# A change to a kernel

A Trainium2 kernel in Tile. Each change is traced through the code before it is run; then its result is given, and at the end why.

## The inputs

From the reference program:

~~~python
D_MODEL = 1024
BATCH = 1
SEQ = 2048
DEPTH = 1
DEC_BATCH = 1
DEC_SEQ = 2048
PAST_LEN = 128
N_MEM = 256
HEAD_DIM = 64
D_HYENA = 512
D_CONF = 256
D_XATTN = 256
N_XHEADS = D_XATTN // HEAD_DIM
D_MIX = D_HYENA + D_CONF + D_XATTN
SHORT_K = 3
CONF_K = 31
FILT_BANDS = 16
FILT_EMB = 1 + 2 * FILT_BANDS
FILT_HIDDEN = 64
DECAY_TARGET = 1e-2
FAST_DECAY_PCT = 0.3
SLOW_DECAY_PCT = 1.5
EPS = 1e-6
P_HY_U = 3 * D_HYENA
P_HY_G = D_HYENA
P_CF_GLU = 2 * D_CONF
P_CF_G = D_CONF
P_XA_Q = D_XATTN
P_XA_G = D_XATTN
D_IN = P_HY_U + P_HY_G + P_CF_GLU + P_CF_G + P_XA_Q + P_XA_G
SPLITS = (P_HY_U,
          P_HY_U + P_HY_G,
          P_HY_U + P_HY_G + P_CF_GLU,
          P_HY_U + P_HY_G + P_CF_GLU + P_CF_G,
          P_HY_U + P_HY_G + P_CF_GLU + P_CF_G + P_XA_Q)
kernel_name = "hybrid_hyena_conformer_memattn_encoder"
_drawn_inputs = setup_inputs
def setup_inputs(seed: int = 0) -> dict:
    key = jax.random.key(seed)
    ks = iter(jax.random.split(key, 40))
    def nrm(shape, scale):
        return jax.random.normal(next(ks), shape, jnp.float32) * scale
    def gain(shape):
        return 1.0 + nrm(shape, 0.02)
    return {
        "x_prompt": nrm((BATCH, SEQ, D_MODEL), 1.0),
        "x_sample": nrm((DEC_BATCH, DEC_SEQ, D_MODEL), 1.0),
        "mem_prompt": nrm((BATCH, N_MEM, D_MODEL), 1.0),
        "mem_sample": nrm((DEC_BATCH, N_MEM, D_MODEL), 1.0),
        "norm_g": gain((DEPTH, D_MODEL)),
        "mem_norm_g": gain((DEPTH, D_MODEL)),
        "w_in": nrm((DEPTH, D_MODEL, D_IN), D_MODEL ** -0.5),
        "hy_short_w": nrm((DEPTH, SHORT_K, P_HY_U), SHORT_K ** -0.5),
        "hy_short_b": nrm((DEPTH, P_HY_U), 0.01),
        "hy_f_w1": nrm((DEPTH, FILT_EMB, FILT_HIDDEN), FILT_EMB ** -0.5),
        "hy_f_b1": nrm((DEPTH, FILT_HIDDEN), 0.1),
        "hy_f_fr1": 1.0 + nrm((DEPTH, FILT_HIDDEN), 0.05),
        "hy_f_w2": nrm((DEPTH, FILT_HIDDEN, FILT_HIDDEN), FILT_HIDDEN ** -0.5),
        "hy_f_b2": nrm((DEPTH, FILT_HIDDEN), 0.1),
        "hy_f_fr2": 1.0 + nrm((DEPTH, FILT_HIDDEN), 0.05),
        "hy_f_w3": nrm((DEPTH, FILT_HIDDEN, FILT_HIDDEN), FILT_HIDDEN ** -0.5),
        "hy_f_b3": nrm((DEPTH, FILT_HIDDEN), 0.1),
        "hy_f_fr3": 1.0 + nrm((DEPTH, FILT_HIDDEN), 0.05),
        "hy_f_w4": nrm((DEPTH, FILT_HIDDEN, 2 * D_HYENA), 0.03 * FILT_HIDDEN ** -0.5),
        "hy_skip": nrm((DEPTH, D_HYENA), 0.1),
        "cf_dw_w": nrm((DEPTH, CONF_K, D_CONF), CONF_K ** -0.5),
        "cf_dw_b": nrm((DEPTH, D_CONF), 0.01),
        "cf_ln_g": gain((DEPTH, D_CONF)),
        "cf_ln_b": nrm((DEPTH, D_CONF), 0.01),
        "xa_w_kv": nrm((DEPTH, D_MODEL, 2 * D_XATTN), D_MODEL ** -0.5),
        "w_out": nrm((DEPTH, D_MIX, D_MODEL), D_MIX ** -0.5),
        "final_g": gain((D_MODEL,)),
    }
def setup_inputs(seed=0):
    import zlib
    import numpy as np
    out = dict(_drawn_inputs(seed))
    spreads = {}
    factors = {'norm_g': 8.0,
     'mem_norm_g': 64.0,
     'hy_short_b': 25.333,
     'hy_f_b1': 3.551,
     'hy_f_fr1': 8.0,
     'hy_f_fr2': 8.0,
     'hy_f_fr3': 8.0,
     'cf_dw_b': 64.0,
     'cf_ln_g': 64.0,
     'cf_ln_b': 64.0,
     'final_g': 7.837}
    for name, (base, spread) in spreads.items():
        noise = np.random.default_rng([zlib.crc32(name.encode()), seed]).standard_normal(out[name].shape)
        drawn = base * np.exp(spread * noise) if base else spread * noise
        out[name] = __import__('jax').numpy.asarray(drawn.astype(out[name].dtype))
    for name, factor in factors.items():
        out[name] = (out[name] * factor).astype(out[name].dtype)
    return out
~~~

## The kernel

This version passes the check below. Parts that the changes do not touch are left out, as marked.

~~~python
import math
from collections import deque
from contextlib import ExitStack
import numpy as np
import concourse.bass as bass
import concourse.tile as tile
from concourse import mybir
from concourse._compat import with_exitstack
F32 = mybir.dt.float32
F32R = mybir.dt.float32r
BF16 = mybir.dt.bfloat16
AF = mybir.ActivationFunctionType
ALU = mybir.AluOpType
AX = mybir.AxisListType
P = 128
L = 2048
D = 1024
KC = D // P
NB = 4
TB = 512
EPS = 1e-6
CK = 31
CH = CK // 2
MAGIC = 12582912.0
C1, C2, C3 = 6.28125, 0.0019350051879882812, 3.0199159819e-07
PI_SAFE = 3.1415925
COL_X0, COL_X1, COL_V, COL_ZH = 0, 512, 1024, 1536
COL_CV, COL_CG, COL_ZC, COL_Q, COL_ZX = 2048, 2304, 2560, 2816, 3072
def _tables():
# ... lines 30 to 33 left out
    bands = (f32(1e-4) * (f32(1) - step) + f32(15) * step).astype(f32)
    ang = ((f32(2.0 * math.pi / L) * bands)[None, :] * n[:, None]).astype(f32)
    z = np.concatenate([t[:, None], np.cos(ang), -np.sin(ang)], axis=1).astype(f32)
    lo, hi = math.log(1e-2) / 1.5, math.log(1e-2) / 0.3
    s = (np.arange(512, dtype=f32) / f32(511)).astype(f32)
    deltas = np.abs(f32(lo) * (f32(1) - s) + f32(hi) * s).astype(f32)
    n1 = np.arange(64)
    n2 = np.arange(64)
    m = 64 * n1[:, None] + n2[None, :]
    pos = np.where(m < L, m, (2 * L - m) % L)
    zt = np.zeros((66, 64, 32), f32)
# ... lines 45 to 47 left out
    k1 = np.arange(64)
    phi = 2 * np.pi * ((m[:32, :, None] * k1[None, None, :]) % 4096) / 4096
    c, sn = np.cos(phi), np.sin(phi)
    t1 = np.zeros((2, 2, 32, 32, 2, 2, 64))
# ... lines 52 to 55 left out
    t4 = np.zeros((2, 64, 64, 2, 32))
    ct, st = c.transpose(2, 1, 0) / 4096, sn.transpose(2, 1, 0) / 4096
    t4[0, :, :, 0], t4[1, :, :, 0] = ct, -st
    t4[0, :, :, 1], t4[1, :, :, 1] = st, ct
    kk = np.arange(32)
    ph = 2 * np.pi * ((m[:, :, None] * kk[None, None, :]) % 4096) / 4096
    tf = np.zeros((2, 64, 32, 2, 2, 32))
    for q in range(2):
        tf[q, :, :, q, 0], tf[q, :, :, q, 1] = np.cos(ph)[:, q::2], -np.sin(ph)[:, q::2]
        tf[q, :, :, q, 1, 0] = ((-1.0) ** n1)[:, None]
    psi = 2 * np.pi * ((n2[:, None] * n2[None, :]) % 64) / 64
    cp, sp = np.cos(psi), np.sin(psi)
    def s2(cc, ss):
        return np.block([[cc, -ss], [ss, cc]])
    def s3(cc, ss):
        return np.block([[cc, ss], [-ss, cc]])
    cpr, spr = cp[:, ::-1], sp[:, ::-1]
    kz = s2(cp, sp)
    kz[64:] = 0
    th = 2 * np.pi * n2[:, None] / 128
    kh = np.zeros((128, 128))
    kh[64:, :64] = np.cos(th) * cp - np.sin(th) * sp
    kh[64:, 64:] = -np.cos(th) * sp - np.sin(th) * cp
    stab = np.stack([s2(cp, sp), s2(cpr, spr), s3(cp.T, sp.T), s3(cpr.T, spr.T), kz, kh], axis=1)
    out = {
        "zt": zt.reshape(66, L), "negt": negt, "delta": np.tile(deltas[None], (128, 1)),
        "t1": t1.reshape(128, 32, 256), "t4": t4.reshape(128, 64, 64), "tf": tf.reshape(128, 32, 128),
        "stab": stab, "ident": np.eye(128),
    }
    return {k: np.ascontiguousarray(v, dtype=f32) for k, v in out.items()}
@with_exitstack
def kernel_body(ctx: ExitStack, tc: tile.TileContext, a: dict):
    nc = tc.nc
    LEAD, PF = 8, 0
    NBT, F5, F2, ML, LP, HB = 6, 2, 3, 0, 1, 4
    PS = bass.MemoryType.PSUM
    xs = (a["x_prompt"], a["x_sample"])
    mems = (a["mem_prompt"], a["mem_sample"])
    outs = (a["y0"], a["y1"])
    dram = ctx.enter_context(tc.tile_pool(name="dram", bufs=1, space=bass.MemoryType.DRAM))
    HD = [[dram.tile([P, L + 2 * CH], F32, name=f"hd{g}{c}") for c in range(2)] for g in range(2)]
    SZ = [[dram.tile([P, L], F32, name=f"sz{g}{c}") for c in range(2)] for g in range(2)]
    QS = [[dram.tile([2, 64, 2, L], F32R, name=f"qs{g}{c}") for c in range(2)] for g in range(2)]
    ZX = [[dram.tile([P, L], F32, name=f"zx{g}{c}") for c in range(2)] for g in range(2)]
    KB = [dram.tile([P, 2048], F32R, name=f"kb{g}") for g in range(2)]
    VT = [dram.tile([P, 1536], F32R, name=f"vt{g}") for g in range(2)]
    YN = [[dram.tile([P, L], F32, name=f"yn{g}{c}") for c in range(2)] for g in range(2)]
    UU = dram.tile([2, 4, P, L], F32, name="uu")
    GG = dram.tile([2, 4, P, L], F32, name="gg")
    XF = dram.tile([32, 129, 512], F32, name="xf")
    X1 = dram.tile([64, 129, 512], F32, name="x1d")
    AA = dram.tile([64, 129, 512], F32, name="aa")
    const = ctx.enter_context(tc.tile_pool(name="const", bufs=1))
    tiny = ctx.enter_context(tc.tile_pool(reuse_waits="tile", name="tiny", bufs=4))
    ident = const.tile([P, P], F32, name="ident")
    va = const.tile([P, 70], F32, name="va")
    vb = const.tile([P, 68], F32, name="vb")
    nc.gpsimd.dma_start(ident, a["ident"])
    nc.gpsimd.dma_start(va, a["va"])
    ones = const.tile([P, P], F32R, name="ones")
    one = const.tile([P, 1], F32, name="one")
    nc.gpsimd.memset(one, 1.0 / 256)
    nc.scalar.copy(ones, one.broadcast_to([P, P]))
    wf = const.tile([P, 384], F32, name="wf")
    dk = const.tile([P, TB + 32], F32, name="dk")
    eps = const.tile([P, 1], F32, name="eps")
    nc.gpsimd.memset(eps, EPS)
    mhalf = const.tile([P, 1], F32, name="mhalf")
    nc.gpsimd.memset(mhalf, -0.5)
    cnt = [0]
    def nm(s):
        cnt[0] += 1
        return f"{s}_{cnt[0]}"
    def psum(c, **tags):
        pools = {t: c.enter_context(tc.tile_pool(reuse_waits="tile", name=nm("ps" + t), bufs=b, space=PS)) for t, b in tags.items()}
        def mk(t):
            return lambda: pools[t].tile([P, TB], F32, tag=t, name=nm(t))
        return [mk(t) for t in tags]
    bgq, fq = deque(), deque()
    pace = {"block": 0, "credit": 0.0, "last": {id(bgq): -1, id(fq): -1}}
    def background(us):
        pace["block"] += 1
        pace["credit"] = min(pace["credit"], us) + us
        chained = set()
        while pace["credit"] > 0:
            for q in (fq, bgq):
                if not q:
                    continue
                cost, chain, fn = q[0]
                if chain and (id(q) in chained or pace["last"][id(q)] == pace["block"]):
                    continue
                if chain:
                    chained.add(id(q))
                q.popleft()
                fn()
                pace["last"][id(q)] = pace["block"]
                pace["credit"] -= cost
                break
            else:
                break
    def drain(q):
        while q:
            q.popleft()[2]()
    def chans(d, g, n):
        return d[g, :, :, n * 64:(n + 2) * 64].rearrange("k c m -> c k m")
    def load_u(q, u, n):
        for g in range(2):
            for i in range(2):
                q.dma_start(u[:, i, :, g, :], UU[g, :, :, (n + i) * 64:(n + i + 1) * 64].rearrange("k c t -> c k t"))
    def split(hi, lo, src, sub_eng=None):
        nc.scalar.copy(hi, src)
        (sub_eng or nc.gpsimd).tensor_tensor(lo, src, hi.bitcast(F32), op=ALU.subtract)
    def rstd_of(src, junk):
        ss = tiny.tile([P, 1], F32, tag="ss", name=nm("ss"))
        nc.scalar.activation(junk, src, AF.Square, accum_out=ss)
        nc.vector.tensor_scalar(ss, ss, 1.0 / D, EPS, op0=ALU.mult, op1=ALU.add)
        nc.gpsimd.tensor_tensor(ss, ss, mhalf, op=ALU.pow)
        return ss
    with ExitStack() as c1:
        pj, tr, ms = psum(c1, pj=2, tr=2, ms=4)
        xtp = c1.enter_context(tc.tile_pool(reuse_waits="tile", name="xtp", bufs=4))
        bigp = c1.enter_context(tc.tile_pool(reuse_waits="tile", name="bigp", bufs=3))
        wp = c1.enter_context(tc.tile_pool(reuse_waits="tile", name="wp", bufs=8))
        smp = c1.enter_context(tc.tile_pool(reuse_waits="tile", name="smp", bufs=6))
        bgp = c1.enter_context(tc.tile_pool(reuse_waits="tile", name="bgp", bufs=2))
        def big(n=2048, dt=F32):
            return bigp.tile([P, n], dt, tag="big", name=nm("big"))
        def sm(n=TB, dt=F32):
            return smp.tile([P, n], dt, tag="sm", name=nm("sm"))
        def bt(n=TB, dt=F32):
            return bgp.tile([P, n], dt, tag="bg", name=nm("bg"), bufs=NBT)
        def ft(n=TB):
            return bgp.tile([P, n], F32, tag=f"f{n}", name=nm("f"), bufs=F5 if n == TB else F2)
        def cf_background(g):
            def start(st, b, c):
                hb = bt(TB + 2 * CH)
                nc.sync.dma_start(hb, HD[g][c][:, b * TB:b * TB + TB + 2 * CH])
                acc = bt()
                nc.gpsimd.tensor_scalar(acc, hb[:, 0:TB], vb[:, c:c + 1], vb[:, 62 + c:63 + c],
                                        op0=ALU.mult, op1=ALU.add)
                st["h", c], st["a", c] = hb, acc
            def tap(st, c, k):
                nc.vector.scalar_tensor_tensor(
                    st["a", c], st["h", c][:, k:k + TB], vb[:, 2 * k + c:2 * k + c + 1], st["a", c],
                    op0=ALU.mult, op1=ALU.add)
            def halves(st, src, tmp):
                st["hi"], st["lo"] = bt(TB, F32R), bt(TB, F32R)
                nc.gpsimd.tensor_tensor(tmp, src[0], src[1], op=ALU.add)
                split(st["hi"], st["lo"], tmp)
            def mean(st):
                mp = ms()
                nc.tensor.matmul(mp, ones, st["hi"], start=True, stop=False)
                nc.tensor.matmul(mp, ones, st["lo"], start=False, stop=True)
                return mp
            def total(st):
                halves(st, [st["a", c] for c in range(2)], st["h", 0][:, 0:TB])
            def center(st):
                mp = mean(st)
                for c in range(2):
                    nc.vector.tensor_tensor(st["a", c], st["a", c], mp, op=ALU.subtract)
                for c in range(2):
                    st["q", c] = st["h", c][:, 0:TB]
                    nc.scalar.activation(st["q", c], st["a", c], AF.Square)
                halves(st, [st["q", c] for c in range(2)], st["q", 1])
            def var(st):
                vp = mean(st)
                nc.scalar.activation(st["q", 0], vp, AF.Sqrt, bias=eps)
                nc.vector.reciprocal(st["q", 0], st["q", 0])
                for c in range(2):
                    nc.gpsimd.tensor_tensor(st["a", c], st["a", c], st["q", 0], op=ALU.mult)
            def outp(st, b, c):
                z = st["q", 1 - c]
                nc.sync.dma_start(z, SZ[g][c][:, b * TB:(b + 1) * TB])
                acc = st["a", c]
                nc.scalar.activation(acc, acc, AF.Silu, bias=vb[:, 66 + c:67 + c], scale=vb[:, 64 + c:65 + c])
                nc.gpsimd.tensor_tensor(acc, acc, z, op=ALU.mult)
                nc.sync.dma_start(YN[g][c][:, b * TB:(b + 1) * TB], acc)
            for b in range(NB):
                st = {}
                bgq.append((0.0, False, lambda st=st, b=b: (start(st, b, 0), start(st, b, 1))))
                for k in range(1, CK):
                    for c in range(2):
                        bgq.append((0.9, False, lambda st=st, c=c, k=k: tap(st, c, k)))
                bgq.append((0.5, True, lambda st=st: total(st)))
                bgq.append((1.4, True, lambda st=st: center(st)))
                bgq.append((3.4, True, lambda st=st: var(st)))
                bgq.append((0.0, True, lambda st=st, b=b: (outp(st, b, 0), outp(st, b, 1))))
        def filter_background():
            fb = big(2048, F32R)
            w4h, w4l, h2h, h2l = (fb[:, i * TB:(i + 1) * TB] for i in range(4))
            def start():
                raw = ft()
                nc.sync.dma_start(raw, a["wf"][:, 384:896])
                split(w4h, w4l, raw)
                nc.sync.dma_start(wf, a["wf"][:, 0:384])
                nc.sync.dma_start(dk[:, 0:TB], a["delta"])
                nc.sync.dma_start(dk[:, TB:TB + 32], a["negt"])
                for t in (h2h, h2l):
                    nc.scalar.activation(t, dk[:, 0:TB], AF.Copy, scale=0.0)
            fw = (wf[0:66, 0:128], wf[:, 128:256], wf[:, 256:384])
            W = 256
            def mlp(st, b, ly):
                if ly == 0:
                    st["h"] = ft(W)
                    nc.sync.dma_start(st["h"][0:66, :], a["zt"][:, b * W:(b + 1) * W])
                h, rows = st["h"], 66 if ly == 0 else P
                ps = ms()
                nc.tensor.matmul(ps[:, 0:W], fw[ly], h[0:rows, :], start=True, stop=True)
                y = ft(W)
                nc.vector.tensor_scalar(y, ps[:, 0:W], va[:, 64 + 2 * ly:65 + 2 * ly], va[:, 65 + 2 * ly:66 + 2 * ly],
                                        op0=ALU.add, op1=ALU.mult)
                k = h
                nc.gpsimd.tensor_scalar(k, y, 1.0 / (2 * math.pi), MAGIC, op0=ALU.mult, op1=ALU.add)
                nc.gpsimd.tensor_scalar(k, k, -MAGIC, 1.0, op0=ALU.add, op1=ALU.mult)
                for cst in (C1, C2, C3):
                    nc.vector.scalar_tensor_tensor(y, k, -cst, y, op0=ALU.mult, op1=ALU.add)
                nc.gpsimd.tensor_scalar(y, y, PI_SAFE, -PI_SAFE, op0=ALU.min, op1=ALU.max)
                if ly < 2:
                    nc.scalar.activation(y, y, AF.Sin)
                    st["h"] = y
                else:
                    nc.scalar.activation(y, y, AF.Sin)
                    for q in range(2):
                        r = slice(q * 64, (q + 1) * 64)
                        hv = [t.rearrange("p (n j) -> p n j", j=64)[r, :, q * 32:(q + 1) * 32] for t in (h2h, h2l)]
                        split(hv[0], hv[1], y[r, :].rearrange("p (n j) -> p n j", n=8))
            tfs = {}
            def taps(b, n):
                n2p = b * 4 + n
                if n % 2 == 0:
                    tfs[n2p // 2] = ft(W)
                    nc.sync.dma_start(tfs[n2p // 2], a["tf"][:, n2p:n2p + 2, :].rearrange("p n k -> p (n k)"))
                pw, hs = ms(), slice(n * P, (n + 1) * P)
                nc.tensor.matmul(pw, h2h[:, hs], w4h, start=True, stop=False)
                nc.tensor.matmul(pw, h2h[:, hs], w4l, start=False, stop=False)
                nc.tensor.matmul(pw, h2l[:, hs], w4h, start=False, stop=True)
                fl = ft()
                nc.scalar.activation(fl, dk[:, 0:TB], AF.Exp, scale=dk[:, TB + n2p:TB + n2p + 1])
                nc.vector.tensor_tensor(fl, pw, fl, op=ALU.mult)
                if n2p == 0:
                    sk = ft()
                    nc.sync.dma_start(sk[0:1, 0:TB], a["hy_skip"])
                    nc.gpsimd.memset(fl[32:33, :], 0.0)
                    nc.vector.tensor_tensor(fl[0:1, :], fl[0:1, :], sk[0:1, 0:TB], op=ALU.add)
                tfs["fl", n2p] = fl
            def spec(b, n):
                n2p = b * 4 + n
                px, fl = ms(), tfs.pop(("fl", n2p))
                nc.tensor.matmul(px, tfs[n2p // 2][:, (n % 2) * P:(n % 2 + 1) * P], fl, start=True, stop=True)
                nc.scalar.copy(fl, px)
                nc.sync.dma_start(XF[n2p, 0:128, :], fl)
            fq.append((0.0, False, start))
            st = {}
            for ly in range(3):
                fq.append((2.6, True, lambda ly=ly: mlp(st, 0, ly)))
            for b in range(8):
                for n in range(4):
                    def step(b=b, n=n):
                        if b or n:
                            spec(b - (n == 0), (n - 1) % 4)
                        taps(b, n)
                        if b < 7 and n:
                            mlp(st, b + 1, n - 1)
                    fq.append((3.2 if b < 7 and n else 0.8, True, step))
            fq.append((0.0, True, lambda: spec(7, 3)))
        xt = {}
        def normed(xb, src, rows_, g0):
            sq, ss = [], tiny.tile([P, 2], F32, tag="ss2", name=nm("ss"))
            acc = tiny.tile([P, 4], F32, tag="ss4", name=nm("acc"))
            for j in range(4):
                sq.append(bt())
                nc.sync.dma_start(sq[j], rows_[j // 2 * P:(j // 2 + 1) * P, j % 2 * TB:(j % 2 + 1) * TB])
                nc.scalar.activation(sq[j], sq[j], AF.Square, accum_out=acc[:, j:j + 1])
            for k in range(0, KC, 4):
                nc.sync.dma_start(xb[:, k:k + 4, :], src[:, k:k + 4, :])
            nc.vector.tensor_tensor(ss, acc[:, 0:4:2], acc[:, 1:4:2], op=ALU.add)
            nc.vector.tensor_scalar(ss, ss, 1.0 / D / 65536, EPS / 65536, op0=ALU.mult, op1=ALU.add)
            nc.gpsimd.tensor_tensor(ss, ss, mhalf.broadcast_to([P, 2]), op=ALU.pow)
            r = ms()[:, 0:256]
            for t in range(2):
                dg = sq[0][:, t * P:(t + 1) * P]
                nc.vector.tensor_scalar(dg, ident, ss[:, t:t + 1], None, op0=ALU.mult)
                nc.tensor.matmul(r[:, t * P:(t + 1) * P], ones.bitcast(F32), dg, start=True, stop=True)
            for k in range(KC):
                nc.vector.scalar_tensor_tensor(xb[:, k, :], xb[:, k, :], va[:, g0 + k:g0 + k + 1], r,
                                               op0=ALU.mult, op1=ALU.mult)
        def load_x(g, tb, mid=None):
            xn = []
            for h in range(2):
                if h and mid:
                    mid()
                xn.append(big().rearrange("p (k t) -> p k t", k=KC))
                normed(xn[h], a["xt"][g, tb, h], xs[g][0, tb * TB + h * 256:tb * TB + (h + 1) * 256, :], 0)
            return xn
        def build_xt(tb, xn):
            xh = xtp.tile([P, KC, TB], F32R, tag="xh", name=nm("xh"))
            xl = xtp.tile([P, KC, TB], F32R, tag="xl", name=nm("xl"))
            for h in range(2):
                hs = slice(h * 256, (h + 1) * 256)
                for k in range(0, KC, 4):
                    ks = slice(k, k + 4)
                    nc.scalar.copy(xh[:, ks, hs], xn[h][:, ks, :])
                    (nc.gpsimd if k < LP else nc.vector).tensor_tensor(
                        xl[:, ks, hs], xn[h][:, ks, :], xh[:, ks, hs].bitcast(F32), op=ALU.subtract)
            xt[tb] = (xh, xl)
        def load_w(col, first=False):
            r = []
            for h in range(2):
                raw = sm()
                nc.sync.dma_start(raw, a["win"][col // P, :, h * 512:(h + 1) * 512])
                for q in range(2):
                    hi = wp.tile([P, 256], F32R, tag="whi", name=nm("whi"))
                    lo = wp.tile([P, 256], F32R, tag="wlo", name=nm("wlo"))
                    split(hi, lo, raw[:, q * 256:(q + 1) * 256], sub_eng=nc.vector if first and q else None)
                    r.append((hi, lo))
            return r
        def proj(w, tb, n=TB):
            ps = pj()
            xh, xl = xt[tb]
            for t0 in range(0, TB, n):
                ts_ = slice(t0, t0 + n)
                for k in range(KC):
                    hi, lo = (t[:, (k % 2) * P:(k % 2 + 1) * P] for t in w[k // 2])
                    nc.tensor.matmul(ps[:, ts_], hi, xh[:, k, ts_], start=k == 0, stop=False)
                    nc.tensor.matmul(ps[:, ts_], hi, xl[:, k, ts_], start=False, stop=False)
                    nc.tensor.matmul(ps[:, ts_], lo, xh[:, k, ts_], start=False, stop=k == KC - 1)
            return ps
        LAG = 64
        def hy_conv(st, ps, ch, tb, dst=None):
            pt = sm(578)
            if tb == 0:
                nc.gpsimd.memset(pt[:, 64:65], 0.0)
            else:
                nc.gpsimd.tensor_scalar(pt[:, 0:65], st["p"][:, 512:577], 1.0, 0.0, op0=ALU.mult, op1=ALU.add)
            nc.scalar.copy(pt[:, 65:577], ps)
            if tb == NB - 1:
                nc.gpsimd.memset(pt[:, 577:578], 0.0)
            st["p"] = pt
            o, e = (LAG if tb == 0 else 0), (512 + (LAG if tb == NB - 1 else 0))
            ct = sm(576)
            w = [va[:, 16 + 12 * k + ch:17 + 12 * k + ch] for k in range(3)]
            nc.scalar.activation(ct[:, o:e], pt[:, o + 1:e + 1], AF.Identity, bias=va[:, 52 + ch:53 + ch], scale=w[1])
            nc.vector.scalar_tensor_tensor(ct[:, o:e], pt[:, o:e], w[0], ct[:, o:e], op0=ALU.mult, op1=ALU.add)
            out = rows(ct[:, o:e]) if dst is None else scatter(dst, tb * TB - LAG + o, e - o)
            nc.vector.scalar_tensor_tensor(out, rows(pt[:, o + 2:e + 2]), w[2], rows(ct[:, o:e]),
                                           op0=ALU.mult, op1=ALU.add)
            return out, o, e
        def scatter(pm, tok, n):
            return pm.rearrange("p (b a) -> p a b", a=32)[:, tok // 64:(tok + n) // 64, :]
        def rows(ap):
            return ap.rearrange("p (a b) -> p a b", b=64)
        def perm_out(pm, dst, ch, g):
            nc.sync.dma_start(dst[g, ch], pm)
        def gate(u, tb, cv):
            out, o, e = cv
            v = scatter(u, tb * TB - LAG + o, e - o)
            nc.gpsimd.tensor_tensor(v, v, out, op=ALU.mult)
        def hy_u(g, i):
            st = {}
            def x1(tb, ps):
                if tb == 0:
                    st["u"] = big()
                hy_conv(st, ps, 4 + i, tb, st["u"])
            def v(tb, ps):
                gate(st["u"], tb, hy_conv(st, ps, 8 + i, tb))
                if tb == NB - 1:
                    perm_out(st["u"], UU, i, g)
            return [(COL_X1 + i * P, x1), (COL_V + i * P, v)]
        def hy_g(g, i):
            st = {}
            def z(tb, ps):
                if tb == 0:
                    st["u"] = big()
                nc.scalar.activation(scatter(st["u"], tb * TB, TB), rows(ps), AF.Silu)
            def x0(tb, ps):
                gate(st["u"], tb, hy_conv(st, ps, i, tb))
                if tb == NB - 1:
                    perm_out(st["u"], GG, i, g)
            return [(COL_ZH + i * P, z), (COL_X0 + i * P, x0)]
        def cf(g, i, small):
            st = {}
            def gt(tb, ps):
                if tb == 0:
                    zt = sm(CH)
                    nc.gpsimd.memset(zt, 0.0)
                    nc.sync.dma_start(HD[g][i][:, 0:CH], zt)
                    nc.sync.dma_start(HD[g][i][:, L + CH:L + 2 * CH], zt)
                    if not small:
                        st["s"] = big()
                st[tb] = sm() if small else st["s"][:, tb * TB:(tb + 1) * TB]
                nc.scalar.activation(st[tb], ps, AF.Sigmoid)
            def cv(tb, ps):
                nc.vector.tensor_tensor(st[tb], ps, st[tb], op=ALU.mult)
                if small:
                    nc.sync.dma_start(HD[g][i][:, CH + tb * TB:CH + (tb + 1) * TB], st[tb])
                elif tb % 2:
                    ds_ = slice((tb - 1) * TB, (tb + 1) * TB)
                    nc.sync.dma_start(HD[g][i][:, CH + (tb - 1) * TB:CH + (tb + 1) * TB], st["s"][:, ds_])
            return [(COL_CG + i * P, gt), (COL_CV + i * P, cv)]
        def silu_out(dst, col):
            def f(tb, ps):
                z = sm()
                nc.scalar.activation(z, ps, AF.Silu)
                nc.sync.dma_start(dst[:, tb * TB:(tb + 1) * TB], z)
            return (col, f)
        def xa_q(g, i):
            def f(tb, ps):
                qh, ql = sm(TB, F32R), sm(TB, F32R)
                nc.scalar.activation(qh, ps, AF.Copy, scale=0.125)
                nc.vector.scalar_tensor_tensor(ql, ps, 0.125, qh.bitcast(F32), op0=ALU.mult, op1=ALU.subtract)
                for j, q in enumerate((qh, ql)):
                    for h in range(2):
                        nc.sync.dma_start(QS[g][i][j, :, h, tb * TB:(tb + 1) * TB].bitcast(F32),
                                          q[64 * h:64 * h + 64, :].bitcast(F32))
            return (COL_Q + i * P, f)
        def kv_background():
            st = {}
            def norm(g):
                st["m", g] = big().rearrange("p (k t) -> p k t", k=KC)
                normed(st["m", g], a["mt"][g], mems[g][0], 8)
                st["p", g] = ms(), ms()
            def fetch(k):
                raw, wh, wl = sm(), bt(TB, F32R), bt(TB, F32R)
                nc.sync.dma_start(raw, a["xa_w_kv"][0, k * P:(k + 1) * P, :])
                split(wh, wl, raw)
                st["w", k] = wh, wl
            def accum(k):
                wh, wl = st["w", k]
                for g in range(2):
                    m = sm(TB, F32R)
                    mh, ml = m[:, 0:256], m[:, 256:512]
                    split(mh, ml, st["m", g][:, k, :], sub_eng=nc.vector)
                    for s, ps in enumerate(st["p", g]):
                        ss = slice(s * P, (s + 1) * P)
                        for j, (m_, w_) in enumerate(((mh, wh), (mh, wl), (ml, wh))):
                            nc.tensor.matmul(ps, m_[:, ss], w_, start=k == 0 and j == 0, stop=k == KC - 1 and j == 2)
            def store(g):
                kv = bt()
# ... lines 494 to 496 left out
                for s, ps in enumerate(st["p", g]):
                    ss = slice(s * 256, (s + 1) * 256)
                    nc.scalar.copy(kv[:, ss], ps[:, 0:256])
                    split(vv[:, :, 0, s, 0:3:2, :], vv[:, :, 1, s, 0:3:2, :],
                          ps[:, 256:512].rearrange("p (i h c) -> p i h c", i=2, h=2), sub_eng=nc.vector)
                nc.sync.dma_start(VT[g].bitcast(F32), vt.bitcast(F32))
                pk = tr()
# ... lines 504 to 509 left out
                for h in range(4):
                    r = slice(64 * (h % 2), 64 * (h % 2) + 64)
                    ro = slice(64 - 64 * (h % 2), 128 - 64 * (h % 2))
                    src = pk[r, (h // 2) * 256:(h // 2 + 1) * 256]
                    nc.scalar.copy(kb[r, h, 0, :], src)
# ... lines 515 to 517 left out
                nc.sync.dma_start(KB[g].bitcast(F32), kt.bitcast(F32))
            bgq.append((4.5, True, lambda: norm(0)))
            bgq.append((4.5, True, lambda: (norm(1), fetch(0))))
            for k in range(KC):
                bgq.append((1.3, True, lambda k=k: (fetch(k + 1) if k < KC - 1 else None, accum(k))))
            for g in range(2):
                bgq.append((4.0, True, lambda g=g: store(g)))
        def a_background(n0):
            st = {}
            def load():
                ut = big()
                st["u"] = ut[:, 0:1024].rearrange("p (i k g t) -> p i k g t", i=2, k=4, g=2)
                st["t"] = ut[:, 1024:1536]
                load_u(nc.sync, st["u"], n0)
                nc.sync.dma_start(st["t"].rearrange("p (n c) -> p n c", n=2), a["t1"][:, n0:n0 + 2, :])
                tt = big(1024, F32R)
                st["h"], st["l"] = tt[:, 0:512], tt[:, 512:1024]
                split(st["h"], st["l"], st["t"])
            def trans(i):
                tp = tr()
                for k in range(4):
                    nc.tensor.transpose(tp[:, k * P:(k + 1) * P], st["u"][:, i, k].rearrange("p g t -> p (g t)"), ident)
                st["uh"], st["ul"] = bt(TB, F32R), bt(TB, F32R)
                split(st["uh"], st["ul"], tp, sub_eng=nc.vector)
            def mult(i, s):
                ss = slice(i * 256 + s * P, i * 256 + (s + 1) * P)
                px = ms()
                nc.tensor.matmul(px, st["h"][:, ss], st["uh"], start=True, stop=False)
                nc.tensor.matmul(px, st["l"][:, ss], st["uh"], start=False, stop=False)
                nc.tensor.matmul(px, st["h"][:, ss], st["ul"], start=False, stop=True)
                xo = sm()
                (nc.scalar.copy if s else nc.vector.tensor_copy)(xo, px)
                nc.sync.dma_start(X1[2 * (n0 + i) + s, 0:128, :], xo)
            bgq.append((0.0, False, load))
            for i in range(2):
                bgq.append((0.7, True, lambda i=i: trans(i)))
                bgq.append((0.7, True, lambda i=i: (mult(i, 0), mult(i, 1))))
        QUEUE = {(0, 0): [kv_background], (0, 4): [lambda: cf_background(0)], (0, 12): [filter_background],
                 (1, 4): [lambda: cf_background(1)],
                 (1, 22): [lambda n=n: a_background(n) for n in range(0, LEAD, 2)]}
        OWN = {COL_X0: 2.2, COL_X1: 2.2, COL_V: 2.2, COL_CV: 0.8, COL_Q: 0.8}
        def own(col):
            base = max(c for c in (COL_X0, COL_X1, COL_V, COL_ZH, COL_CV, COL_CG, COL_ZC, COL_Q, COL_ZX) if c <= col)
            return OWN.get(base, 0.1)
        seq = []
        for g in range(2):
            ch = [cf(g, 0, g == 0)] if g == 0 else [[c] for c in cf(g, 0, False)]
            ch += [[c] for c in cf(g, 1, False)]
            ch += [[silu_out(SZ[g][i], COL_ZC + i * P)] for i in range(2)]
            ch += [[c] for i in range(4) for c in hy_u(g, i)]
            ch += [[c] for i in range(4) for c in hy_g(g, i)]
            xa = [c for i in range(2) for c in (silu_out(ZX[g][i], COL_ZX + i * P), xa_q(g, i))]
            ch += [[xa[0]], [xa[1]], xa[2:4]] if g == 0 else [[c] for c in xa]
            seq += [(g, n, cs) for n, cs in enumerate(ch)]
        ready = {}
        def prefetch(idx):
            if idx < len(seq) and idx not in ready:
                ready[idx] = [load_w(col, idx == 0) for col, _ in seq[idx][2]]
        xn = load_x(0, 0, lambda: prefetch(0))
        n = 0
        for idx, (g, n_, cs) in enumerate(seq):
            if n_ == 0:
                n = 0
            if True:
                first, last = idx == 0, g == 0 and (idx + 1 == len(seq) or seq[idx + 1][0] == 1)
                prefetch(idx)
                ws = ready.pop(idx)
                if first:
                    nc.scalar.dma_start(vb, a["vb"])
                    build_xt(0, xn)
                    xn = load_x(0, 1)
                for tb in range(NB):
                    if first and tb > 0:
                        build_xt(tb, xn)
                        xn = load_x(0, tb + 1) if tb < NB - 1 else None
                    for w, (_, f) in zip(ws, cs):
                        f(tb, proj(w, tb, 256 if first and tb < HB else TB))
                    if last:
                        build_xt(tb, xn)
                        xn = load_x(1, tb + 1) if tb < NB - 1 else None
                    else:
                        background(sum(5.0 - own(col) for col, _ in cs))
                    if tb == 2 and not last and g == 0 and idx + 2 < len(seq) and seq[idx + 2][0] == 1:
                        xn = load_x(1, 0)
                    if tb == PF:
                        prefetch(idx + 1)
                n += len(cs)
                for f in QUEUE.get((g, n - 1 if g else n - 2), ()):
                    f()
        drain(fq)
        drain(bgq)
    wop = ctx.enter_context(tc.tile_pool(reuse_waits="tile", name="wop", bufs=1))
    wo = [[wop.tile([P, D], F32R, name=f"wo{j}{k}") for k in range(KC)] for j in range(2)]
    woh, wol = wo
    ynp = wop.tile([P, 4, 2, L], F32, name="ynp")
    with ExitStack() as c2:
        ms, tr, pa, po_ = psum(c2, ms=2, tr=3, pa=2, po=1)
        sp = c2.enter_context(tc.tile_pool(reuse_waits="tile", name="sp2", bufs=2))
        def tl_(tag, bufs, n=TB, dt=F32):
            return sp.tile([P, n], dt, tag=tag, name=nm(tag), bufs=bufs)
        def t_in():
            return tl_("in", 8)
        def t_out():
            return tl_("o", 5)
        kvs = {}
        def load_kv(g):
            kt, vt = ((woh[0:2], (woh[3], wol[4])), (wol[0:2], wol[2:4]))[g]
            for i in range(2):
                nc.gpsimd.dma_start(kt[i], KB[g][:, i * 1024:(i + 1) * 1024])
                nc.gpsimd.dma_start(vt[i][:, 0:768], VT[g][:, i * 768:(i + 1) * 768])
            kvs[g] = ([t.rearrange("p (h q m) -> p h q m", h=2, q=2) for t in kt],
                      [t[:, 0:768].rearrange("p (j m c) -> p j m c", j=2, m=2) for t in vt])
        qn = [0]
        def queries(g, i, tb):
            qt = (woh[2], wol[5])[qn[0] % 2]
            qn[0] += 1
            nc.gpsimd.dma_start(qt.rearrange("p (h t) -> p h t", h=2),
                                QS[g][i][:, :, :, tb * TB:(tb + 1) * TB].rearrange("q r h t -> (q r) h t"))
            return qt
        pn = [0]
        pts = ((wol[6], wol[7]), (woh[4], woh[5]), (woh[6], woh[7]), (wol[0], wol[1]), (wol[2], wol[3]))
        def attention(g, i, tb, qy):
# ... lines 640 to 644 left out
            for u in range(2):
                pth, ptl = (x.rearrange("p (k t) -> p k t", k=4) for x in pts[pn[0] % (5 if pn[0] < 10 else 3)])
                pn[0] += 1
                for t in range(2):
# ... lines 649 to 654 left out
                    mx = tiny.tile([P, 2], F32, tag="mx", name=nm("mx"))
                    se = tiny.tile([P, 2], F32, tag="se", name=nm("se"))
# ... lines 657 to 659 left out
                    for h in range(2):
                        nc.scalar.activation(e[:, h * 256:(h + 1) * 256], sc[:, h * 256:(h + 1) * 256], AF.Exp,
                                             bias=mx[:, h:h + 1], accum_out=se[:, h:h + 1])
                    nc.vector.reciprocal(se, se)
                    ev = e.rearrange("p (h m) -> p h m", h=2)
                    nc.gpsimd.tensor_tensor(ev, ev, se.unsqueeze(2).broadcast_to([P, 2, 256]), op=ALU.mult)
                    tp = tr()
                    for k in range(4):
                        nc.tensor.transpose(tp[:, k * P:(k + 1) * P], e[:, k * P:(k + 1) * P], ident)
                    tv = tp.rearrange("p (k t) -> p k t", k=4)
                    ts_ = slice(t * P, (t + 1) * P)
                    split(pth[:, :, ts_], ptl[:, :, ts_], tv, sub_eng=nc.vector)
                for n in range(12):
                    h, m, j = n // 6, n // 3 % 2, n % 3
                    nc.tensor.matmul(o[:, u * 256:(u + 1) * 256], vt[i][:, j // 2, m, 64 * h:64 * h + P],
                                     (pth, ptl, pth)[j][:, 2 * h + m, :], start=n == 0, stop=n == 11)
            nc.vector.tensor_tensor(ynp[:, 2 + i, g, tb * TB:(tb + 1) * TB], o, y, op=ALU.mult)
            if tb == NB - 1:
                nc.sync.dma_start(ynp[:, en // 2, en % 2, :], YN[en % 2][en // 2])
        ua = {}
        def a_load(n):
            q = nc.gpsimd if n < LEAD + 2 else nc.sync
            u4 = tl_("u4", 2, 1024).rearrange("p (i k g t) -> p i k g t", i=2, k=4, g=2)
            load_u(q, u4, n)
            t1 = tl_("t1", 2, 512)
            q.dma_start(t1.rearrange("p (n c) -> p n c", n=2), a["t1"][:, n:n + 2, :])
            ua[n // 2] = u4, t1
        def stage_a(n):
# ... lines 688 to 691 left out
            th, tl = tl_("th", 2, 256, F32R), tl_("tl", 2, 256, F32R)
            split(th, tl, t1[:, i * 256:(i + 1) * 256])
            tp = tr()
            for k in range(4):
                nc.tensor.transpose(tp[:, k * P:(k + 1) * P], u4[:, i, k].rearrange("p g t -> p (g t)"), ident)
            uh, ul = tl_("k0", 3, TB, F32R), tl_("k1", 3, TB, F32R)
            split(uh, ul, tp, sub_eng=nc.vector)
            for s in range(2):
                ss = slice(s * P, (s + 1) * P)
                px = pa()
                nc.tensor.matmul(px, th[:, ss], uh, start=True, stop=False)
# ... lines 703 to 720 left out
        def spectrum(x, t):
            pk = ms()
            nc.tensor.matmul(pk, stab[:, t, :], x, start=True, stop=True)
            kr, ki = tl_("k0", 3), tl_("k1", 3)
            nc.vector.tensor_copy(kr[0:64, :], pk[0:64, :])
            nc.vector.tensor_copy(kr[64:128, :], pk[0:64, :])
            nc.scalar.activation(ki[0:64, :], pk[64:128, :], AF.Copy, scale=-1.0)
            nc.vector.tensor_copy(ki[64:128, :], pk[64:128, :])
            return kr, ki
        def wo_load(k):
            for h in range(2):
                raw, hs = t_in(), slice(h * TB, (h + 1) * TB)
                nc.sync.dma_start(raw, a["w_out"][0, k * P:(k + 1) * P, hs])
                split(woh[k][:, hs], wol[k][:, hs], raw)
        def fetch(d, k):
            x = t_in()
            for r in range(2):
                if d is XF:
                    src = d[:, 0:128, :].rearrange("n (q r k) c -> n q r k c", q=2, r=2)[:, :, r, k, :]
                else:
                    src = d[:, 64 * r + k, :]
                nc.sync.dma_start(x[64 * r:64 * r + 64, :], src)
            return x
        blocks = [(g, i, tb) for g in range(2) for i in range(2) for tb in range(NB)]
        def more_b(k):
            nonlocal nb
            for _ in range(k):
                if nb < 33:
                    stage_b(nb)
                    nb += 1
        def more_a(k):
            nonlocal na
            for _ in range(k):
                if na < 32:
                    stage_a(na)
                    na += 1
        stab = sp.tile([P, 6, P], F32, name="stab", bufs=1)
# ... lines 758 to 786 left out
    with ExitStack() as c3:
        ms, tr = psum(c3, ms=5, tr=3)
        sp = c3.enter_context(tc.tile_pool(reuse_waits="tile", name="sp3", bufs=2))
        fg = sp.tile([P, D], F32, name="fg", bufs=1)
        nc.sync.dma_start(fg, a["final_g"].rearrange("(o d) -> o d", o=1).broadcast_to([P, D]))
        ynv = ynp.rearrange("p c g (n1 n2) -> p (c g) n1 n2", n2=64)
        def tokens(x, g, n):
            return x[0, :, :].rearrange("(n1 n2) d -> n1 n2 d", n2=64)[:, 2 * n:2 * n + 2, :]
        g8 = None
        for n in range(32):
            i = n % 2
            if i == 0:
                g8 = sp.tile([P, 4, 2, P], F32, tag="g8", name=nm("g8"))
                for g in range(2):
                    nc.sync.dma_start(g8[:, :, g, :], chans(GG, g, n))
                t4 = sp.tile([P, 4, 64], F32, tag="t4", name=nm("t4"))
                nc.sync.dma_start(t4, a["t4"][:, 2 * n:2 * n + 4, :])
            at = sp.tile([P, 2, TB], F32, tag="at", name=nm("at"), bufs=3)
            for r in range(2):
                nc.sync.dma_start(at[64 * r:64 * r + 64, :, :], AA[:, 64 * r + 2 * n:64 * r + 2 * n + 2, :])
            xr = sp.tile([P, D], F32, tag="xr", name=nm("xr"), bufs=4)
# ... lines 808 to 813 left out
            mf = sp.tile([P, TB], F32, tag="mf", name=nm("mf"))
# ... lines 815 to 818 left out
            mh = sp.tile([P, 8, P], F32R, tag="mh", name=nm("mh"))
            ml = sp.tile([P, 8, P], F32R, tag="ml", name=nm("ml"))
# ... lines 821 to 832 left out
            junk = sp.tile([P, D], BF16, tag="junk", name=nm("junk"))
# ... lines 834 to 838 left out
    def cols(v):
        return v.reshape(-1, P).T
    def twice(v):
        return np.concatenate([v.reshape(64, 1)] * 2, axis=0)
    va = [cols(a[k]) for k in ("norm_g", "mem_norm_g", "hy_short_w", "hy_short_b")]
# ... lines 844 to 852 left out
    win = a["w_in"][0].reshape(KC, P, -1, P).transpose(2, 1, 0, 3).reshape(-1, P, D)
# ... lines 854 to 856 left out
_INS = ["x_prompt", "x_sample", "mem_prompt", "mem_sample", "hy_skip", "xa_w_kv", "w_out", "final_g"]
def kernel(**inputs):
# ... lines 859 to 862 left out
    for name, v in [(n, inputs[n]) for n in _INS] + list(_tables().items()) + list(_layout(inputs).items()):
        v = np.ascontiguousarray(v)
        arrays[f"in_{name}_dram"] = v
        aps[name] = nc.dram_tensor(f"in_{name}_dram", v.shape, mybir.dt.from_np(v.dtype), kind="ExternalInput").ap()
    for i in range(2):
        aps[f"y{i}"] = nc.dram_tensor(f"out_{i}_dram", (1, L, D), F32, kind="ExternalOutput").ap()
# ... lines 869 to 873 left out
~~~

## The check

Each version is built for the chip and then run in the instruction-level simulator with its race detector on. The run must end, and the outputs must be finite and agree with the reference within bounds. A version can fail by a data race, a semaphore race, a deadlock, NaN or inf, wrong values, a read of memory that it has not written, or a refusal by the build. The simulator fills memory that was never written with NaN and refuses most reads of bytes that still belong to an earlier tile. Tile gives a tile its slot at its first write; tiles of one tag take their slots in the order in which the code first writes them, while other ready work may be reordered; a deadlock over slots is found when the kernel is built.

## Change 1, to the kernel above

~~~diff
--- before.py
+++ after.py
@@ -100,6 +100,7 @@
     KB = [dram.tile([P, 2048], F32R, name=f"kb{g}") for g in range(2)]
     VT = [dram.tile([P, 1536], F32R, name=f"vt{g}") for g in range(2)]
     YN = [[dram.tile([P, L], F32, name=f"yn{g}{c}") for c in range(2)] for g in range(2)]
+    WS = [dram.tile([26, P, D], F32R, name=f"ws{j}") for j in range(2)]
     UU = dram.tile([2, 4, P, L], F32, name="uu")
     GG = dram.tile([2, 4, P, L], F32, name="gg")
     XF = dram.tile([32, 129, 512], F32, name="xf")
@@ -175,7 +176,7 @@
         pj, tr, ms = psum(c1, pj=2, tr=2, ms=4)
         xtp = c1.enter_context(tc.tile_pool(reuse_waits="tile", name="xtp", bufs=4))
         bigp = c1.enter_context(tc.tile_pool(reuse_waits="tile", name="bigp", bufs=3))
-        wp = c1.enter_context(tc.tile_pool(reuse_waits="tile", name="wp", bufs=8))
+        wp = c1.enter_context(tc.tile_pool(reuse_waits="tile", name="wp", bufs=4))
         smp = c1.enter_context(tc.tile_pool(reuse_waits="tile", name="smp", bufs=6))
         bgp = c1.enter_context(tc.tile_pool(reuse_waits="tile", name="bgp", bufs=2))
         def big(n=2048, dt=F32):
@@ -358,16 +359,20 @@
                     (nc.gpsimd if k < LP else nc.vector).tensor_tensor(
                         xl[:, ks, hs], xn[h][:, ks, :], xh[:, ks, hs].bitcast(F32), op=ALU.subtract)
             xt[tb] = (xh, xl)
-        def load_w(col, first=False):
+        def load_w(g, col, first=False):
             r = []
             for h in range(2):
-                raw = sm()
-                nc.sync.dma_start(raw, a["win"][col // P, :, h * 512:(h + 1) * 512])
-                for q in range(2):
-                    hi = wp.tile([P, 256], F32R, tag="whi", name=nm("whi"))
-                    lo = wp.tile([P, 256], F32R, tag="wlo", name=nm("wlo"))
-                    split(hi, lo, raw[:, q * 256:(q + 1) * 256], sub_eng=nc.vector if first and q else None)
-                    r.append((hi, lo))
+                hs = slice(h * TB, (h + 1) * TB)
+                hi = wp.tile([P, TB], F32R, tag="whi", name=nm("whi"))
+                lo = wp.tile([P, TB], F32R, tag="wlo", name=nm("wlo"))
+                if g == 0:
+                    raw = sm()
+                    nc.sync.dma_start(raw, a["win"][col // P, :, hs])
+                    split(hi, lo, raw, sub_eng=nc.vector if first and h else None)
+                for t, d in ((hi, WS[0]), (lo, WS[1])):
+                    t, d = t.bitcast(F32), d[col // P, :, hs].bitcast(F32)
+                    nc.sync.dma_start(*((d, t) if g == 0 else (t, d)))
+                r.append((hi, lo))
             return r
         def proj(w, tb, n=TB):
             ps = pj()
@@ -375,7 +380,7 @@
             for t0 in range(0, TB, n):
                 ts_ = slice(t0, t0 + n)
                 for k in range(KC):
-                    hi, lo = (t[:, (k % 2) * P:(k % 2 + 1) * P] for t in w[k // 2])
+                    hi, lo = (t[:, (k % 4) * P:(k % 4 + 1) * P] for t in w[k // 4])
                     nc.tensor.matmul(ps[:, ts_], hi, xh[:, k, ts_], start=k == 0, stop=False)
                     nc.tensor.matmul(ps[:, ts_], hi, xl[:, k, ts_], start=False, stop=False)
                     nc.tensor.matmul(ps[:, ts_], lo, xh[:, k, ts_], start=False, stop=k == KC - 1)
@@ -394,7 +399,8 @@
             o, e = (LAG if tb == 0 else 0), (512 + (LAG if tb == NB - 1 else 0))
             ct = sm(576)
             w = [va[:, 16 + 12 * k + ch:17 + 12 * k + ch] for k in range(3)]
-            nc.scalar.activation(ct[:, o:e], pt[:, o + 1:e + 1], AF.Identity, bias=va[:, 52 + ch:53 + ch], scale=w[1])
+            nc.gpsimd.tensor_scalar(ct[:, o:e], pt[:, o + 1:e + 1], w[1], va[:, 52 + ch:53 + ch],
+                                    op0=ALU.mult, op1=ALU.add)
             nc.vector.scalar_tensor_tensor(ct[:, o:e], pt[:, o:e], w[0], ct[:, o:e], op0=ALU.mult, op1=ALU.add)
             out = rows(ct[:, o:e]) if dst is None else scatter(dst, tb * TB - LAG + o, e - o)
             nc.vector.scalar_tensor_tensor(out, rows(pt[:, o + 2:e + 2]), w[2], rows(ct[:, o:e]),
@@ -552,7 +558,7 @@
             for i in range(2):
                 bgq.append((0.7, True, lambda i=i: trans(i)))
                 bgq.append((0.7, True, lambda i=i: (mult(i, 0), mult(i, 1))))
-        QUEUE = {(0, 0): [kv_background], (0, 4): [lambda: cf_background(0)], (0, 12): [filter_background],
+        QUEUE = {(0, 0): [kv_background], (0, 4): [lambda: cf_background(0)], (1, 0): [filter_background],
                  (1, 4): [lambda: cf_background(1)],
                  (1, 22): [lambda n=n: a_background(n) for n in range(0, LEAD, 2)]}
         OWN = {COL_X0: 2.2, COL_X1: 2.2, COL_V: 2.2, COL_CV: 0.8, COL_Q: 0.8}
@@ -572,7 +578,7 @@
         ready = {}
         def prefetch(idx):
             if idx < len(seq) and idx not in ready:
-                ready[idx] = [load_w(col, idx == 0) for col, _ in seq[idx][2]]
+                ready[idx] = [load_w(seq[idx][0], col, idx == 0) for col, _ in seq[idx][2]]
         xn = load_x(0, 0, lambda: prefetch(0))
         n = 0
         for idx, (g, n_, cs) in enumerate(seq):
~~~

### Trace

**Step 1. The hunks in order.**
- New DRAM tiles `WS[0]`, `WS[1]`, `[26, P, D]` F32R.
- Pool `wp`: `bufs` goes from 8 to 4 for tags `whi` and `wlo`.
- `load_w` takes `g`. Tiles become `[P, TB]`, two pairs per column. At g=0 it splits and stores to `WS`; at g=1 it loads from `WS`.
- `proj` indexes `w[k // 4]` and `(k % 4) * P`.
- `hy_conv`: the centre tap moves from ScalarE to GpSimd.
- `QUEUE`: `filter_background` moves from (0, 12) to (1, 0). Affected: `fq` and `bgq` timing, tags `big`, `bg`, `f512`, `f256`, PSUM tag `ms`.
- `prefetch` passes `seq[idx][0]` as `g`.

**Step 2. Weight tiles.** Per tag, 8 × 256 × 4 = 8192 bytes before and 4 × 512 × 4 = 8192 after. A column used four of eight slots and now uses two of four, so capacity in columns is unchanged. `proj`: k=0 reads w[0][:, 0:128], k=3 reads w[0][:, 384:512], k=4 reads w[1][:, 0:128], k=7 reads w[1][:, 384:512]. Half h=1 holds win columns 512:1024, which are chunks 4 to 7. Correct.

**Step 3. WS contents.** D_IN = 1536+512+512+256+256+256 = 3328, so there are 26 column blocks, indices 0 to 25. Does g=1 read a block that g=0 never wrote? Both passes build the same columns from `cf`, `silu_out`, `hy_u`, `hy_g` and `xa_q`, and each g=0 `load_w` stores both halves. The first g=1 prefetch is issued during the last g=0 entry, whose own weights were loaded earlier. Every read therefore follows its store in code order, and the shared tile `WS[j]` carries the dependency. The bitcasts are 4 bytes to 4 bytes.

**Step 4. GpSimd centre tap.** Operands `ct`, `pt`, `va` are all SBUF; PSUM `ps` is still read by `nc.scalar.copy`. The arithmetic is x·w[1] + bias, as before. Range o+1 to e+1 lies inside the 578 columns of `pt`. Legal.

**Step 5. What moving the filter does to `bgq`.** While `fq` was non-empty it spent credit first. Now `fq` is empty for all of g=0, so `cf_background(0)` advances faster. Does this place it badly when another user of tag `bg` appears? `bg` has NBT = 6 slots. One cf block holds `hb` × 2 and `acc` × 2. After `total`, `hi` and `lo` bring it to six. `center` releases those through its `mean` and at once makes a new `hi`, `lo`; they are released only by the matmuls of `var`. So after `total`, and again after `center`, all six slots are held.

**Step 6. The other user.** `load_x(1, 0)` runs at `tb == 2` when `seq[idx + 2][0] == 1`. The g=0 entries are one pair, 2+2 singles, 8+8 for `hy_u` and `hy_g` (idx 0 to 20), then idx 21 (ZX), 22 (Q) and 23 (pair). The call falls in idx 22, after the `background` call of that tb. `normed` first writes four `bt()` tiles, then `r = ms()`, fed by `dg = sq[0]`.

**Step 7. Pace up to the queueing of cf.** The kv items are 12 chained ones, one per block, over idx 1 to 3. cf is queued at key (0, 4), when n = 6, after idx 4. Credit there is 9.8.

**Step 8. Pace, cf block b=0.** idx 5 to 12 give 2.8 per block. Block 1 has min(9.8, 2.8)+2.8 = 5.6. Tap 60 needs cumulative credit above 59·0.9 = 53.1. At block 18 it is 5.6+17·2.8 = 53.2, so the tap runs, leaving −0.8. Block 19: 2.0, `total`, 1.5. Block 20: 4.3, `center`, 2.9. Block 21: 5.6, `var`, 2.2. Block 22: 5.0, `outp`, then b=1 starts in the same block, since `start` and taps are not chained.

**Step 9. Pace, b=1 and b=2.** Block 32 (end of idx 12): cumulative 33.0. idx 13 (ZH, 4.9 each) brings 52.6 at block 36. Block 37 (idx 14): 55.4, tap 60, 1.4 left; `total` is refused because `last` equals the block. Blocks 38, 39, 40: `total`, `center`, `var`, leaving 2.2. Block 41 (idx 15): 7.1, `outp`, b=2 starts. Block 44: 21.8; block 48: 33.0; block 52: 52.6; block 53: tap 60; blocks 54 to 56: `total`, `center`, `var`.

**Step 10. Pace, b=3.** Block 57 (idx 19): 7.1. Block 60: 21.8. Block 64 (idx 20): 33.0. idx 21 (4.9 each): 52.6 at block 68. idx 22 gives 4.2: block 69 reaches 56.8, tap 60, 2.8 left. Block 70: 7.0, `total`, 6.5. Block 71: 8.4, `center`, 7.0, and `var` is refused as a second chained item. Block 71 is tb = 2 of idx 22.

**Step 11. Consequence.** `load_x(1, 0)` is emitted exactly between `center` and `var` of b=3, with all six `bg` slots held. `sq[0]` needs a slot. The nearest release is `hi`/`lo`, after the matmuls of `var`. Could those run ahead as ready work? They write `vp = ms()`, and `r = ms()` of `normed` comes earlier in code. Tiles of tag `ms` are first written in code order, so `vp` waits for `r`, even with PSUM slots free. `r` needs `dg` in `sq[0]`. The cycle is `sq[0]` → release of `hi` → `vp` → `r` → `sq[0]`. `hb` and `acc` are freed only by `outp`, after `var`, so no other slot opens.

**Step 12. Does the old placement avoid it?** With the filter queued after idx 12, about 84 units of credit go to `fq` before block 71. cf then stands near the middle of the b=2 taps, holding four slots; `sq[1]` to `sq[3]` cycle through the second free one. The cycle is new.

**Step 13. Remaining place: `big` in g=1.** `fb` holds one of three slots for roughly 36 blocks or somewhat more from (1, 0). The `cf` and `hy` users need one or two, and `a_background` starts only at (1, 22), after `fq` has emptied. No second cycle shows.

**Step 14. Weighing.** The weight cache, indexing and GpSimd tap hold. The moved queue entry puts `load_x(1, 0)` where `bg` is full and `ms` order forbids the release. This follows from compile-time pacing, so it is met on every schedule. The forecast is a slot deadlock found at build.

Verdict before the run: it deadlocks (chance of passing: 5 in 100).

### Result

The version deadlocked.

~~~text
DeadlockException: Deadlock detected!
Tile f_696_5565 (needed by I-5566, InstDMACopy from kernel.py::298) is waiting for a slot of tag 'f512' of pool 'bgp' (bufs=2); all of that tag's slots are held by f_675_5389, f_695_5562.
Tile big_598_4851 (needed by I-4866, InstDMACopy from kernel.py::331) is waiting for a slot of tag 'big' of pool 'bigp' (bufs=3); all of that tag's slots are held by big_563_4641, big_571_4674, big_590_4818.
Tile bg_566_4644 (needed by I-4645, InstDMACopy from kernel.py::328) is waiting for a slot of tag 'bg' of pool 'bgp' (bufs=6); all of that tag's slots are held by bg_492_4053, bg_493_4055, bg_494_4057, bg_495_4059, bg_561_4636, bg_562_4637.
Tile whi_676_5398 (needed by I-5400, InstDMACopy from kernel.py::374) is waiting for a slot of tag 'whi' of pool 'wp' (bufs=4); all of that tag's slots are held by whi_606_4884, whi_608_4888, whi_666_5276, whi_668_5280.
Tile wlo_677_5399 (needed by I-5401, InstDMACopy from kernel.py::374) is waiting for a slot of tag 'wlo' of pool 'wp' (bufs=4); all of that tag's slots are held by wlo_607_4885, wlo_609_4889, wlo_667_5277, wlo_669_5281.
If the tiles on a line above must be live at the same time, raise bufs= for their tag or give some of them another tag.
  line 875, in kernel: with tile.TileContext(nc, schedule_with_timeline_sim=True) as tc:
~~~

## Trying a fix

Step 11 found it. The message's bg_566_4644 is `sq[0]`; bg_492 to bg_495 are `hb` and `acc`, bg_561 and bg_562 are the `hi` and `lo` of `center`. Moving `load_x(1, 0)` one block later puts `var` before it and keeps the new filter placement.

~~~diff
--- before.py
+++ after.py
@@ -604,5 +604,5 @@
                     else:
                         background(sum(5.0 - own(col) for col, _ in cs))
-                    if tb == 2 and not last and g == 0 and idx + 2 < len(seq) and seq[idx + 2][0] == 1:
+                    if tb == NB - 1 and not last and g == 0 and idx + 2 < len(seq) and seq[idx + 2][0] == 1:
                         xn = load_x(1, 0)
                     if tb == PF:
~~~

Block 72 has 8.4 credit, so `var` is emitted before the load, `vp` precedes `r`, and four `bg` slots stay held. `normed` needs two: one for `sq[0]`, one cycling. The last entry calls no `background`, so its loads find the same two. `build_xt(0, xn)` still follows the load. The remaining risk is a fault in the weight cache or the later filter that the deadlock hid; the counts of `big`, `f512` and `whi` show none. Chance of passing: 86 in 100.

The patched version passed the check.

The run confirms that `var` before `load_x(1, 0)` frees enough `bg` slots and that no hidden fault shows in the check; it was not run on a chip. The patch cures the fault. In the code the load now stands after idx 22's last projection instead of before it. The safe placement still rests on the credit counts, since any change to `own` or a queue cost can move `center` and `var`.

## Why change 1 failed

Tiles of one tag are first written in code order, so the build deadlocks when a slot's release needs a tile of some tag (`vp`) while an earlier tile of that tag (`r`) cannot be written until that slot is free. This is the stated slot rule. Before the change `fq` took the credit first, so only `hb` and `acc` were held when `load_x(1, 0)` was emitted. Pacing is fixed Python arithmetic, so the order is set at build time.

On a chip. The build stops while the instructions are being ordered, so no program exists and nothing reaches a chip.

The trace in hindsight. The forecast was right. Steps 10 and 11 decided it; the block counts 18 to 71 and their credits recount as written. Step 12 has a false value, "near the middle of the b=2 taps": replaying both queues gives 51 of 60 taps done at block 71. Its four held slots and 84 units (83.8) stand. The result settles the doubts about space, `WS` and the GpSimd tap for the check: the patched version keeps all three and passes. It also bears out step 13, since no separate cycle showed once the `bg` one was gone.

To carry over. When background work paced by a credit counter is moved to another queue point, replay the counter to each foreground call that takes tiles of the same tag. Check how many slots the half-finished job holds there, and whether its release needs a tile of a shared tag that the code writes after one of the foreground call's, which itself waits for such a slot.
